# A change to a kernel

A Trainium2 kernel in Tile. Each change is traced through the code before it is run; then its result is given, and at the end why.

## The inputs

From the reference program:

~~~python
D_MODEL = 1024
BATCH = 1
SEQ = 512
DEPTH = 2
CHUNK = 64
Q_BLOCK = 128
N_MEM = 256
N_A_LAYERS = DEPTH // 2
N_B_LAYERS = DEPTH - N_A_LAYERS
EPS = 1e-6
M_HEADS = 4
M_HEAD_DIM = D_MODEL // M_HEADS
M_WIDTH = M_HEADS * M_HEAD_DIM
CONV_W = 4
B_HEADS = 8
QK_NOPE = 128
QK_ROPE = 64
QK_HEAD = QK_NOPE + QK_ROPE
V_HEAD = 128
B_WIDTH = B_HEADS * V_HEAD
Q_LORA = 384
KV_LORA = 256
ROPE_THETA = 10000.0
MEM_HEADS = 4
MEM_HEAD_DIM = 128
MEM_WIDTH = MEM_HEADS * MEM_HEAD_DIM
A_IN = 2 * M_WIDTH + 3 * M_WIDTH + 2 * M_HEADS + 2 * MEM_WIDTH
B_IN = Q_LORA + B_WIDTH + 2 * MEM_WIDTH
A_MIX = M_WIDTH + MEM_WIDTH
B_MIX = B_WIDTH + MEM_WIDTH
kernel_name = "yoco_mlstm_mla_memory_trunk"
~~~

The reference program's inputs, by name, type and shape:

~~~text
x: float32 [1, 512, 1024]
mem: float32 [1, 256, 1024]
positions: int32 [1, 512]
a_norm: float32 [1, 1024]
a_w_in: float32 [1, 1024, 6152]
a_conv_w: float32 [1, 4, 2048]
a_conv_b: float32 [1, 2048]
a_ig_bias: float32 [1, 4]
a_fg_bias: float32 [1, 4]
a_h_norm: float32 [1, 1024]
a_w_out: float32 [1, 1536, 1024]
b_norm: float32 [1, 1024]
b_w_in: float32 [1, 1024, 2432]
b_q_lat_norm: float32 [1, 384]
b_w_q_up: float32 [1, 384, 1536]
b_q_gain: float32 [1, 192]
b_w_out: float32 [1, 1536, 1024]
kv_norm: float32 [1024]
w_kv_a: float32 [1024, 320]
kv_lat_norm: float32 [256]
w_kv_b: float32 [256, 2048]
k_gain: float32 [192]
mem_norm: float32 [1024]
mem_w_kv: float32 [2, 1024, 1024]
mem_q_gain: float32 [2, 128]
mem_k_gain: float32 [2, 128]
~~~

## The kernel

This version passes the check below. Parts that the changes do not touch are left out, as marked.

~~~python
from contextlib import ExitStack
import concourse.bass as bass
import concourse.tile as tile
from concourse import mybir
from concourse._compat import with_exitstack
from concourse.masks import make_identity
F32 = mybir.dt.float32
F32R = mybir.dt.float32r
I32 = mybir.dt.int32
BF16 = mybir.dt.bfloat16
AF = mybir.ActivationFunctionType
ALU = mybir.AluOpType
AX = mybir.AxisListType
P = 128
S = 512
NT = 4
D = 1024
KT = 8
NM = 256
EPS = 1e-6
_PV = {}
_n = 0
for _name, _w in (("an", 8), ("bn", 8), ("kvn", 8), ("mn", 8), ("cw", 64), ("cb", 16), ("hn", 8),
                  ("qlg", 3), ("kvlg", 2), ("mqg", 2), ("mkg", 2), ("qgn", 1), ("kgn", 1), ("gb", 1),
                  ("qgr", 64), ("kgr", 64), ("inv", 32)):
    _PV[_name] = _n
    _n += _w
NPV = _n
NS2 = 7
ROUND = 1.5 * 2.0 ** 23
TURN = (5.112087819725275e-08, 3.2437010161333668e-12, -2.4743378162384033e-05, -1.0299422801979132e-09)
TWO_PI = (6.283203125, -1.7881393432617188e-05, 6.357301909411278e-08)
PI = 3.1415925
def weave(main, side, n=1):
    for _ in main:
        for _ in range(n):
            next(side, None)
    for _ in side:
        pass
def chain(*gens):
    for g in gens:
        yield from g
def drain(g):
    for _ in g:
        pass
@with_exitstack
def trunk(ctx: ExitStack, tc: tile.TileContext, pv_d, pos_d, x_d, memT_d, wmem_d, wg_d, wa_d, woa_d,
          wkva_d, wql_d, wb_d, wkvb_d, wqup_d, wob_d, out_d):
    nc = tc.nc
    V, A, G, PE = nc.vector, nc.scalar, nc.gpsimd, nc.tensor
    cp = ctx.enter_context(tc.tile_pool(name="cp", bufs=1))
    wp = ctx.enter_context(tc.tile_pool(name="wp", bufs=1))
    sp = ctx.enter_context(tc.tile_pool(name="sp", bufs=1))
    dp = ctx.enter_context(tc.tile_pool(name="dp", bufs=1, space=bass.MemoryType.DRAM))
    pp = ctx.enter_context(tc.tile_pool(name="pp", bufs=1, space=bass.MemoryType.PSUM))
    cnt = [0]
    def nm(s):
        cnt[0] += 1
        return f"{s}_{cnt[0]}"
    def st(shape, tag, bufs=1, dt=F32):
        return sp.tile(shape, dt, tag=tag, bufs=bufs, name=nm(tag))
    def tiny(shape, dt=F32):
        return sp.tile(shape, dt, tag="tiny", bufs=40, name=nm("tiny"))
    def s2(shape=(P, 512)):
        return st(list(shape), "s2", NS2)
    def acc(shape=(P, 512)):
        return pp.tile(list(shape), F32, tag="acc", bufs=4, name=nm("acc"))
    def att(shape=(P, 512)):
        return pp.tile(list(shape), F32, tag="att", bufs=2, name=nm("att"))
    def tps(shape=(P, 512)):
        return pp.tile(list(shape), F32, tag="tp", bufs=2, name=nm("tp"))
    pv = cp.tile([P, NPV], F32, name="pv")
    pos = cp.tile([P, NT], I32, name="pos")
    ident = cp.tile([P, P], F32, name="ident")
    mhalf = cp.tile([P, 16], F32, name="mhalf")
    one = cp.tile([P, 1], F32, name="one")
# ... lines 77 to 79 left out
    warm = cp.tile([P, 1], F32, name="warm")
    A.activation(warm, one, AF.Exp)
    def col(name, i=0):
        o = _PV[name] + i
        return pv[:, o:o + 1]
    def split(hi, lo, src, scale=None):
        if scale is None:
            A.activation(hi, src, AF.Copy)
            V.tensor_tensor(out=lo, in0=src, in1=hi.bitcast(F32), op=ALU.subtract)
        else:
            A.activation(hi, src, AF.Identity, scale=scale)
            V.scalar_tensor_tensor(out=lo, in0=src, scalar=scale, in1=hi.bitcast(F32),
                                   op0=ALU.mult, op1=ALU.subtract)
    def load(src, nk, ncol, gain=None, pieces=1):
        n = nk * ncol
        raw = wp.tile([P, 1024], F32, tag="wr", bufs=2, name=nm("wr"))
        hi = wp.tile([P, 1024], F32R, tag="wh", bufs=2, name=nm("wh"))
        lo = wp.tile([P, 1024], F32R, tag="wl", bufs=2, name=nm("wl"))
        nc.sync.dma_start(raw[:, :n], src)
        r3 = raw[:, :n].rearrange("p (k c) -> p k c", k=nk)
        if gain is not None:
            G.tensor_tensor(out=r3, in0=r3, in1=gain.unsqueeze(2).broadcast_to([P, nk, ncol]), op=ALU.mult)
        for i in range(pieces):
            ps_ = slice(i * n // pieces, (i + 1) * n // pieces)
            split(hi[:, ps_], lo[:, ps_], raw[:, ps_])
        return (hi[:, :n].rearrange("p (k c) -> p k c", k=nk), lo[:, :n].rearrange("p (k c) -> p k c", k=nk))
    def prod(items, start, stop):
        left = {}
        for it in items:
            left[id(it[0])] = left.get(id(it[0]), 0) + 1
        seen = set()
        for ps, a_, w_, lhs in items:
            for x in a_:
                PE.matmul(ps, x if lhs else w_[0], w_[0] if lhs else x,
                          start=start and id(ps) not in seen, stop=False)
                seen.add(id(ps))
        for ps, a_, w_, lhs in items:
            left[id(ps)] -= 1
            PE.matmul(ps, a_[0] if lhs else w_[1], w_[1] if lhs else a_[0], start=False,
                      stop=stop and left[id(ps)] == 0)
    def prod_tok(pss, act, w, nk, k0, first, last, done=None):
        n = len(pss)
        step = 1 if last else 2
        for t0 in range(0, n, step):
# ... lines 124 to 127 left out
            if step == 2 or t0 % 2 == 1:
                yield
    def sub(pair, *idx):
        return (pair[0][idx], pair[1][idx])
    def rpow(out, ss, mul, add, n):
        t = tiny([P, n])
        G.tensor_scalar(t, ss, mul, add, op0=ALU.mult, op1=ALU.add)
        G.tensor_tensor(out=out, in0=t, in1=mhalf[:, :n], op=ALU.pow)
    def sqsum(src, accum, scale=1.0):
        j = st([P, 512], "junk", 1, BF16)
        A.activation(j[:, :src.shape[-1]], src, AF.Square, scale=scale, accum_out=accum)
    def proj_T(w, hT, ps):
        for k in range(0, KT, 4):
            prod([(ps, sub(hT, slice(None), j), sub(w, slice(None), j), False) for j in range(k, k + 4)],
                 k == 0, k == 4)
            yield
    def rows(hT, k, t):
        return sub(hT, slice(None), k, slice(t * P, (t + 1) * P))
    def silu2(out, src, t=None):
        t = s2() if t is None else t
        A.activation(t, src, AF.Tanh, scale=0.5)
        V.scalar_tensor_tensor(out=out, in0=t, scalar=1.0, in1=src, op0=ALU.add, op1=ALU.mult)
    rs_mem = cp.tile([P, 2], F32, name="rs_mem")
    gg = cp.tile([P, 3], F32, name="gg")
# ... lines 152 to 170 left out
        def tok(k, t):
            i = (slice(None), k % 4, slice(t * P, (t + 1) * P))
            return his[k // 4][i], los[k // 4][i]
# ... lines 174 to 182 left out
    def mem_kv(l, mT, mkT, mv, preload=None):
        for half in range(2):
# ... lines 185 to 188 left out
            if half == 0:
# ... lines 190 to 199 left out
                for t in range(2):
                    for h in range(4):
                        hs = slice(h * P, (h + 1) * P)
                        V.tensor_scalar(mks[t][:, hs], mks[t][:, hs], r[:, t, h:h + 1], None, op0=ALU.mult)
            else:
                for t in range(2):
                    A.activation(mv[:, t], pss[t], AF.Identity, scale=rs_mem[:, t:t + 1])
                for t in range(2):
                    tp = tps([P, 4, P])
                    for h in range(4):
                        PE.transpose(tp[:, h], mks[t][:, h * P:(h + 1) * P], ident)
                    A.activation(mkT[:, :, t * P:(t + 1) * P], tp, AF.Identity, scale=gg[:, l:l + 1])
    def mem_proj(w_d, hT, gain, tag, mu):
        mq = [st([P, 2, S], tag[0], tag[1]) for _ in range(4)]
        sz = mq[1::2]
        mq = mq[0::2]
        rq = st([P, NT, 4], "rq", 1)
        ss = tiny([P, NT, 4])
        mu.extend((mq, sz, rq))
        pss = [acc() for _ in range(NT)]
        for c in range(4):
            w = load(w_d[c], 2, 512, None if gain is None else pv[:, _PV[gain] + 2 * c:_PV[gain] + 2 * c + 2])
            yield from prod_tok(pss, lambda k, t: rows(hT, k, t), w, 2, 2 * c, c == 0, c == 3)
        qs = []
        for t in range(NT):
            q = s2()
            qs.append(q)
            A.activation(q, pss[t], AF.Copy)
            for h in range(4):
                sqsum(q[:, h * P:(h + 1) * P], ss[:, t, h:h + 1])
        rpow(rq.rearrange("p a b -> p (a b)"), ss.rearrange("p a b -> p (a b)"), 1.0, P * EPS, 16)
        for c in range(4):
            w = load(w_d[4 + c], KT, P, None if gain is None else pv[:, _PV[gain]:_PV[gain] + KT])
            ps = acc()
            yield from proj_T(w, hT, ps)
            silu2(sz[c // 2][:, c % 2], ps)
            tp = tps([P, 4, P])
            for h in range(4):
                PE.transpose(tp[:, h], qs[c][:, h * P:(h + 1) * P], ident)
            for j in range(2):
                V.tensor_copy(mq[j][:, :, c * P:(c + 1) * P], tp[:, 2 * j:2 * j + 2])
            yield
    def softmax_rows(ps, n, rq, ncol):
        mx = tiny([P, n])
        V.tensor_reduce(mx, ps, axis=AX.X, op=ALU.max)
        nb = tiny([P, n])
        V.scalar_tensor_tensor(out=nb, in0=mx, scalar=-1.0, in1=rq, op0=ALU.mult, op1=ALU.mult)
        pr = s2([P, 512])
        p3 = pr[:, :n * ncol].rearrange("p (a b) -> p a b", a=n)
        sm = tiny([P, n])
        for j in range(n):
            A.activation(p3[:, j], ps[:, j], AF.Exp, bias=nb[:, j:j + 1], scale=rq[:, j:j + 1],
                         accum_out=sm[:, j:j + 1])
        V.reciprocal(sm, sm)
        for j in range(n):
            V.tensor_scalar(p3[:, j], p3[:, j], sm[:, j:j + 1], None, op0=ALU.mult)
        return p3
    def gate_out(yT, row, ps, sz):
        y = s2()
        V.scalar_tensor_tensor(out=y, in0=ps, scalar=0.5, in1=sz, op0=ALU.mult, op1=ALU.mult)
        split(yT[0][:, row], yT[1][:, row], y)
    def mem_attn(mu, mkT, mv, yT):
        mq, sz, rq = mu
        prs, pTs = {}, {}
        def scores(h):
            prs[h] = []
            for j in range(2):
                ps = att([P, 2, 256])
                for t in range(2):
                    tt = 2 * j + t
                    PE.matmul(ps[:, t], mq[h // 2][:, h % 2, tt * P:(tt + 1) * P], mkT[:, h], start=True, stop=True)
                prs[h].append(softmax_rows(ps, 2, rq[:, 2 * j:2 * j + 2, h], 256))
        def trans(h):
            pT = st([P, 2, S], "s4", 2)
            for kt in range(2):
                tp = tps()
                for t in range(NT):
                    PE.transpose(tp[:, t * P:(t + 1) * P], prs[h][t // 2][:, t % 2, kt * P:(kt + 1) * P], ident)
                if kt == 0:
                    A.activation(pT[:, kt], tp, AF.Copy)
                else:
                    V.tensor_copy(pT[:, kt], tp)
            pTs[h] = pT
        def values(h):
            ps = att()
            for kt in range(2):
                PE.matmul(ps, mv[:, kt, h * P:(h + 1) * P], pTs[h][:, kt], start=kt == 0, stop=kt == 1)
            gate_out(yT, 8 + h, ps, sz[h // 2][:, h % 2])
        for i in range(6):
            if 0 <= i - 1 < 4:
                trans(i - 1)
            if i < 4:
                scores(i)
            if 0 <= i - 2 < 4:
                values(i - 2)
            yield
    def load_x(src, eng):
        xs = []
        for half in range(2):
            ts = []
            for j in range(2):
                t_ = st([P, 2, 512], "u4", 5)
                eng.dma_start(t_, src[j * 256:(j + 1) * 256, half * 512:(half + 1) * 512]
                              .rearrange("(t p) c -> p t c", p=P))
                ts += [t_[:, 0], t_[:, 1]]
            xs.append(ts)
        return xs
    def out_proj(w_d, yT, done):
        for half in range(2):
            pss = [acc() for _ in range(NT)]
            for c in range(6):
                w = load(w_d[half * 6 + c], 2, 512)
                yield from prod_tok(pss, lambda k, t: rows(yT, (8, 9, 10, 11, 0, 1, 2, 3, 4, 5, 6, 7)[k], t), w, 2, 2 * c,
                                    c == 0, c == 5, lambda t, ps: done(half, t, ps))
    A.dma_start(pv, pv_d)
    A.dma_start(pos, pos_d)
    tabs = cp.tile([P, 4, NT, 64], F32, name="tabs")
    def rope_tables():
# ... lines 318 to 325 left out
        def rnd(out, src, mag=1.0):
            V.tensor_scalar(out, src, ROUND * mag, ROUND * mag, op0=ALU.add, op1=ALU.subtract)
        def tt(out, x, y, op):
            V.tensor_tensor(out=out, in0=x, in1=y, op=op)
        def fma(out, x, c, y):
            V.scalar_tensor_tensor(out=out, in0=x, scalar=c, in1=y, op0=ALU.mult, op1=ALU.add)
# ... lines 332 to 335 left out
        V.tensor_scalar(t1, a0, TURN[0], None, op0=ALU.mult)
# ... lines 337 to 339 left out
        V.tensor_scalar(t1, a1, TURN[2], None, op0=ALU.mult)
# ... lines 341 to 346 left out
        def reduce():
            V.tensor_scalar(t1, r, 0.15915494309189535, None, op0=ALU.mult)
            rnd(t1, t1)
            for c in TWO_PI:
                fma(r, t1, -c, r)
# ... lines 352 to 360 left out
        cs = t2.rearrange("p (a b) -> p a b", a=NT)
        for i, gname in enumerate(("qgr", "kgr")):
            o = _PV[gname]
            g1 = pv[:, o:o + 32].unsqueeze(1).broadcast_to([P, NT, 32])
            g2 = pv[:, o + 32:o + 64].unsqueeze(1).broadcast_to([P, NT, 32])
            tt(tabs[:, 2 * i, :, 0:32], cs, g1, ALU.mult)
            tt(tabs[:, 2 * i, :, 32:64], cs, g2, ALU.mult)
            V.tensor_scalar(a1, t1, -1.0, None, op0=ALU.mult)
            tt(tabs[:, 2 * i + 1, :, 0:32], a1.rearrange("p (a b) -> p a b", a=NT), g2, ALU.mult)
            tt(tabs[:, 2 * i + 1, :, 32:64], sn, g1, ALU.mult)
    def new_mkv():
        return st([P, 4, NM], "mkT"), st([P, 2, 512], "mv")
    V.tensor_tensor(out=gg[:, 0:2], in0=pv[:, _PV["mqg"]:_PV["mqg"] + 2],
                    in1=pv[:, _PV["mkg"]:_PV["mkg"] + 2], op=ALU.mult)
    V.tensor_tensor(out=gg[:, 2:3], in0=col("qgn"), in1=col("kgn"), op=ALU.mult)
    pre = {}
    def early(q):
        if q < 2:
            pre[q] = load(wmem_d[0, q], 2, 512, pieces=2)
    mT, mnorm = load_memT(True, early)
    mkT, mv = new_mkv()
    hT = (st([P, KT, S], "hTh", 1, F32R), st([P, KT, S], "hTl", 1, F32R))
    yT = (st([P, 12, S], "yTh", 1, F32R), st([P, 12, S], "yTl", 1, F32R))
    def x_prep(xs, hT):
        rs = tiny([P, NT])
        sa = tiny([P, 2, NT])
        for half in range(2):
            for t in range(NT):
                if t % 2:
                    j = st([P, 512], "junk", 1, BF16)
                    V.scalar_tensor_tensor(out=j, in0=xs[half][t], scalar=1.0, in1=xs[half][t], op0=ALU.mult,
                                           op1=ALU.mult, accum_out=sa[:, half, t:t + 1])
                else:
                    sqsum(xs[half][t], sa[:, half, t:t + 1])
        V.tensor_tensor(out=sa[:, 0], in0=sa[:, 0], in1=sa[:, 1], op=ALU.add)
        rpow(rs, sa[:, 0], 1.0 / D, EPS, NT)
        for half in range(2):
# ... lines 398 to 410 left out
    for _ in range(3):
        next(kv0)
    mnorm()
    next(xp)
    weave(kv0, xp)
    bcol = cp.tile([P, NT, 4, 4], F32, name="bcol")
    em = cp.tile([P, NT, 4], F32, name="em")
    m4 = st([P, S], "m4")
    def gates():
        w = load(wg_d, KT, 36)
        ps = acc([36, S])
        prod([(ps, sub(hT, slice(None), k), sub(w, slice(None), k), False) for k in range(KT)], True, True)
        gw = st([36, 2, S], "s4", 2)
        fr = gw[32:36, 0]
        e = gw[32:36, 1]
        A.activation(fr, ps[32:36], AF.Identity, bias=pv[32:36, _PV["gb"]:_PV["gb"] + 1])
        A.activation(e, fr, AF.Abs)
        A.activation(e, e, AF.Exp, scale=-1.0)
        A.activation(e, e, AF.Ln, bias=one[32:36])
        lf = s2([4, S])
        V.scalar_tensor_tensor(out=lf, in0=fr, scalar=0.0, in1=e, op0=ALU.min, op1=ALU.subtract)
# ... lines 432 to 437 left out
        V.tensor_tensor_scan(b, mask, lf, 0.0, op0=ALU.mult, op1=ALU.add)
        R = s2([P, S])
        V.memset(R, 0.0)
        V.tensor_tensor(out=R[0:4], in0=ir, in1=b, op=ALU.subtract)
        b3 = b.rearrange("p (a b) -> p a b", a=NT)
        T = tiny([4, 3, 4])
        V.tensor_copy(T[:, 0], b3[:, :, P - 1])
        V.tensor_tensor(out=T[:, 1, 0:3], in0=T[:, 0, 0:3], in1=T[:, 0, 1:4], op=ALU.add)
        V.tensor_tensor(out=T[:, 2, 0:2], in0=T[:, 1, 0:2], in1=T[:, 0, 2:4], op=ALU.add)
# ... lines 447 to 456 left out
        V.scalar_tensor_tensor(out=lf, in0=b, scalar=-1.0, in1=ir, op0=ALU.mult, op1=ALU.subtract)
        V.tensor_scalar(lf, lf, 85.0, None, op0=ALU.min)
        tp = tps([P, NT, P])
# ... lines 460 to 463 left out
        tp = tps([P, NT, 4])
# ... lines 465 to 469 left out
    def a_qk(h):
        i0 = 8 + 20 * (h // 2) + 12 * (h % 2)
        for name in "qk":
            heads[h][name] = st([P, 2, S], "qk", 4)
        for i in range(4):
            w = load(wa_d[i0 + i], KT, P)
            ps = acc()
            yield from proj_T(w, hT, ps)
            j = (8 if i >= 2 else 0) + 2 * h + i % 2
            raw = s2()
            A.activation(raw, ps, AF.Copy)
            u = s2()
            V.tensor_scalar(u, raw, col("cw", 48 + j), col("cb", j), op0=ALU.mult, op1=ALU.add)
            for d in range(1, 4):
                V.scalar_tensor_tensor(out=u[:, d:], in0=raw[:, :S - d], scalar=col("cw", (3 - d) * 16 + j),
                                       in1=u[:, d:], op0=ALU.mult, op1=ALU.add)
            silu2(heads[h]["qk"[i // 2]][:, i % 2], u, raw)
            yield
    def tok_proj(i0, evac):
        pss = [acc() for _ in range(NT)]
        for c in range(4):
            w = load(wa_d[i0 + c], 2, 512)
            yield from prod_tok(pss, lambda k, t: rows(hT, k, t), w, 2, 2 * c, c == 0, c == 3, evac)
    def a_v(pr):
        vs = []
        for j in range(2):
            v = st([P, NT, 258], "v", 2)
            G.memset(v[:, :, 256:258], 1.0)
            heads[2 * pr + j]["v"] = v
            vs.append(v)
        def evac(t, ps):
            for j in range(2):
                A.activation(vs[j][:, t, 0:256], ps[:, j * 256:(j + 1) * 256], AF.Copy)
        return tok_proj(12 + 20 * pr, evac)
    def a_oz(h):
        gt = st([P, NT, 256], ("gt", "z4")[h % 2])
        heads[h]["g"] = gt
        def evac(t, ps):
            th = s2()
            A.activation(th, ps, AF.Tanh, scale=0.5)
            V.scalar_tensor_tensor(out=th[:, 256:], in0=th[:, 256:], scalar=1.0, in1=ps[:, 256:],
                                   op0=ALU.add, op1=ALU.mult)
            V.scalar_tensor_tensor(out=gt[:, t], in0=th[:, :256], scalar=1.0, in1=th[:, 256:],
                                   op0=ALU.add, op1=ALU.mult)
        return tok_proj(8 + 20 * (h // 2) + (8, 16)[h % 2], evac)
    OFF = (0, 512, 896, 1152)
    def blk(c, i):
        o = OFF[c] + (i - c) * P
        return slice(o, o + P)
    def a_attn(h):
        q, k, v, gt = (heads[h][n] for n in "qkvg")
        mb = s2()
        G.partition_broadcast(mb, m4[32 * h:32 * h + 1, :])
        e = st([P, 1280], "e", 1)
        for c in range(NT):
            dg = e[:, blk(c, c)]
            G.tensor_scalar(dg, mb[:, c * P:(c + 1) * P], -1.0, bcol[:, c, 0, h:h + 1], op0=ALU.mult, op1=ALU.add)
            G.affine_select(dg, dg, pattern=[[1, P]], compare_op=ALU.is_ge, fill=-1.0e5, base=0,
                            channel_multiplier=-1)
            A.activation(dg, dg, AF.Exp)
            for i in range(c + 1, NT):
                A.activation(e[:, blk(c, i)], mb[:, i * P:(i + 1) * P], AF.Exp, bias=bcol[:, c, i - c, h:h + 1],
                             scale=-1.0)
        for c in range(NT):
            n = (NT - c) * P
            ps = att()
            for d in range(2):
                PE.matmul(ps[:, :n], k[:, d, c * P:(c + 1) * P], q[:, d, c * P:], start=d == 0, stop=d == 1)
            es = e[:, OFF[c]:OFF[c] + n]
            V.scalar_tensor_tensor(out=es, in0=ps[:, :n], scalar=1.0 / 64.0, in1=es, op0=ALU.mult, op1=ALU.mult)
            if c == 1:
                yield
        yield
        num = st([P, NT, 258], "s4", 2)
        ss = tiny([P, NT])
        for i in range(NT):
            ps = att()
            for c in range(i + 1):
                PE.matmul(ps[:, :258], e[:, blk(c, i)], v[:, c], start=c == 0, stop=c == i)
            A.activation(num[:, i], ps[:, :258], AF.Copy)
            sqsum(num[:, i, 0:256], ss[:, i:i + 1])
            if i == 1:
                yield
        den = tiny([P, NT])
        V.scalar_tensor_tensor(out=den, in0=num[:, :, 256], scalar=-1.0, in1=num[:, :, 256], op0=ALU.mult, op1=ALU.max)
        V.tensor_tensor(out=den, in0=den, in1=em[:, :, h], op=ALU.max)
        V.reciprocal(den, den)
        V.tensor_tensor(out=ss, in0=ss, in1=den, op=ALU.mult)
        V.tensor_tensor(out=ss, in0=ss, in1=den, op=ALU.mult)
        r = tiny([P, NT])
        rpow(r, ss, 1.0 / 256, EPS, NT)
        V.scalar_tensor_tensor(out=r, in0=den, scalar=0.25, in1=r, op0=ALU.mult, op1=ALU.mult)
        for i in range(NT):
            V.scalar_tensor_tensor(out=num[:, i, 0:256], in0=num[:, i, 0:256], scalar=r[:, i:i + 1], in1=gt[:, i],
                                   op0=ALU.mult, op1=ALU.mult)
        yield
        yield
        for d in range(2):
            tp = tps()
            for i in range(NT):
                PE.transpose(tp[:, i * P:(i + 1) * P], num[:, i, d * P:(d + 1) * P], ident)
            row = 2 * h + d
            split(yT[0][:, row], yT[1][:, row], tp, col("hn", row))
        yield
    mu = []
    drain(mem_proj(wa_d, hT, None, ("u4", 5), mu))
    weave(chain(a_qk(0), a_v(0), a_oz(0)), mem_attn(mu, mkT, mv, yT))
    rope_tables()
    weave(chain(a_qk(1), a_oz(1)), a_attn(0))
    weave(chain(a_qk(2), a_v(1), a_oz(2)), a_attn(1))
    weave(chain(a_qk(3), a_oz(3)), a_attn(2))
    x1 = []
    x1_d = dp.tile([S, D], F32, name="x1_d")
    ss1 = cp.tile([P, NT, 2], F32, name="ss1")
    def a_done(half, t, ps):
        V.tensor_tensor(out=x1[half][t], in0=ps, in1=x1[half][t], op=ALU.add)
        sqsum(x1[half][t], ss1[:, t, half:half + 1])
        nc.sync.dma_start(x1_d[t * P:(t + 1) * P, half * 512:(half + 1) * 512], x1[half][t])
    x1.extend(load_x(x_d, nc.sync))
    op = out_proj(woa_d, yT, a_done)
    at = a_attn(3)
    for _ in range(12):
        next(op)
        next(at, None)
    drain(at)
    mT, _ = load_memT(False)
    drain(op)
    mkT, mv = new_mkv()
    kv1 = mem_kv(1, mT, mkT, mv)
    hT = (st([P, KT, S], "hTh", 1, F32R), st([P, KT, S], "hTl", 1, F32R))
    yT = (st([P, 12, S], "yTh", 1, F32R), st([P, 12, S], "yTl", 1, F32R))
    def b_prep():
        for t in range(NT):
            s1 = tiny([P, 1])
            V.tensor_tensor(out=s1, in0=ss1[:, t, 0:1], in1=ss1[:, t, 1:2], op=ALU.add)
            rs = tiny([P, 1])
            rpow(rs, s1, 1.0 / D, EPS, 1)
            for half in range(2):
                xn = s2()
                V.tensor_scalar(xn, x1[half][t], rs, None, op0=ALU.mult)
                tp = tps([P, 4, P])
                for k in range(4):
                    PE.transpose(tp[:, k], xn[:, k * P:(k + 1) * P], ident)
                split(hT[0][:, half * 4:half * 4 + 4, t * P:(t + 1) * P],
                      hT[1][:, half * 4:half * 4 + 4, t * P:(t + 1) * P], tp)
            yield
    weave(kv1, b_prep())
    sspe = cp.tile([P, NT], F32, name="sspe")
    ckT = tuple([t_[:, k] for k in range(2)] for t_ in [st([P, 2, S], "u4", 5, F32R) for _ in range(2)])
    ql = [st([P, 2, S], "u4", 5, F32R) for _ in range(3)]
    qlT = ([ql[0][:, 0], ql[0][:, 1], ql[1][:, 0]], [ql[2][:, 0], ql[2][:, 1], ql[1][:, 1]])
    class Latent:
        def __init__(self, w_d, ncol, gain, n, dstT, gname):
            self.w_d, self.ncol, self.gain, self.n, self.dstT, self.gname = w_d, ncol, gain, n, dstT, gname
        def mm(self):
            self.pss = [acc() for _ in range(NT)]
            for c in range(4):
                w = load(self.w_d[c], 2, self.ncol, pv[:, _PV[self.gain] + 2 * c:_PV[self.gain] + 2 * c + 2])
                yield from prod_tok([ps[:, :self.ncol] for ps in self.pss], lambda k, t: rows(hT, k, t), w, 2, 2 * c,
                                    c == 0, c == 3)
        def evac(self):
            ss = tiny([P, NT])
            self.cs = []
            for t in range(NT):
                c_ = s2()
                self.cs.append(c_)
                A.activation(c_[:, :self.ncol], self.pss[t][:, :self.ncol], AF.Copy)
                sqsum(c_[:, :self.n], ss[:, t:t + 1])
                if self.ncol > self.n:
                    sqsum(c_[:, self.n:self.ncol], sspe[:, t:t + 1])
            r = tiny([P, NT])
            rpow(r, ss, 1.0 / self.n, EPS, NT)
            for t in range(NT):
                c_ = self.cs[t][:, :self.n]
                V.tensor_scalar(c_, c_, r[:, t:t + 1], None, op0=ALU.mult)
        def trans(self):
            for k in range(self.n // P):
                tp = tps()
                for t in range(NT):
                    PE.transpose(tp[:, t * P:(t + 1) * P], self.cs[t][:, k * P:(k + 1) * P], ident)
                split(self.dstT[0][k], self.dstT[1][k], tp, col(self.gname, k))
    lk = Latent(wkva_d, 320, "kvn", 256, ckT, "kvlg")
    lq = Latent(wql_d, 384, "bn", 384, qlT, "qlg")
    def rope(out, src, ti, tmp, tab):
        G.tensor_tensor(out=out, in0=src, in1=tab(2 * ti, 0, 64), op=ALU.mult)
        G.tensor_tensor(out=tmp[..., 0:32], in0=src[..., 32:64], in1=tab(2 * ti + 1, 0, 32), op=ALU.mult)
        G.tensor_tensor(out=tmp[..., 32:64], in0=src[..., 0:32], in1=tab(2 * ti + 1, 32, 64), op=ALU.mult)
        G.tensor_tensor(out=out, in0=out, in1=tmp, op=ALU.add)
    kb = st([P, NT, 64], "m4")
    drain(lk.mm())
    lk.evac()
    for t in range(NT):
        rope(kb[:, t], lk.cs[t][:, 256:320], 1, st([P, 64], "qt", 2), lambda i, a, b, t=t: tabs[:, i, t, a:b])
    drain(lq.mm())
    lk.trans()
    lq.evac()
    mu = []
    mp = mem_proj(wb_d, hT, "bn", ("qk", 4), mu)
    for _ in range(4):
        next(mp)
    lq.trans()
    drain(mp)
    pairs = {}
    def lat(c, k, t):
        return c[0][k][:, t * P:(t + 1) * P], c[1][k][:, t * P:(t + 1) * P]
    def b_z(p, c):
        sz = pairs[p]["z"]
        w = load(wb_d[8 + 2 * p + c], KT, P, pv[:, _PV["bn"]:_PV["bn"] + KT])
        ps = acc()
        yield from proj_T(w, hT, ps)
        silu2(sz[:, c], ps)
        yield
    def b_kv(p):
        d = pairs.setdefault(p, {})
        kns = st([P, NT, 256], "s4", 2)
        krs = s2([P, NT, P])
        d["v"] = vt = st([P, NT, 256], ("gt", "mkT")[p % 2])
        d["rr"] = st([P, 2, S], "v", 2)
        d["z"] = st([P, 2, S], ("z4", "mv")[p % 2])
        d["ks"] = kns, krs
        w = load(wkvb_d[p], 2, 512)
        for t in range(NT):
            ps = acc()
            prod([(ps, lat(ckT, k, t), sub(w, slice(None), k), True) for k in range(2)], True, True)
            V.tensor_copy(kns[:, t], ps[:, 0:256])
            A.activation(vt[:, t], ps[:, 256:512], AF.Copy)
            ss = tiny([P, 2])
            for h in range(2):
                sqsum(kns[:, t, h * P:(h + 1) * P], ss[:, h:h + 1])
            V.tensor_scalar(ss, ss, sspe[:, t:t + 1], None, op0=ALU.add)
            r2 = tiny([P, 2])
            rpow(r2, ss, 1.0 / 192, EPS, 2)
            for h in range(2):
                hs = slice(h * P, (h + 1) * P)
                V.tensor_scalar(kns[:, t, hs], kns[:, t, hs], r2[:, h:h + 1], None, op0=ALU.mult)
                G.tensor_scalar(krs[:, t, h * 64:(h + 1) * 64], kb[:, t], r2[:, h:h + 1], None, op0=ALU.mult)
            yield
    def b_kvT(p):
        d = pairs[p]
        kns, krs = d["ks"]
        d["kn"] = kn = st([P, 2, S], "qk", 4)
        for h in range(2):
            tp = tps()
            for t in range(NT):
                PE.transpose(tp[:, t * P:(t + 1) * P], kns[:, t, h * P:(h + 1) * P], ident)
            A.activation(kn[:, h], tp, AF.Identity, scale=gg[:, 2:3])
        tp = tps()
        for t in range(NT):
            PE.transpose(tp[:, t * P:(t + 1) * P], krs[:, t], ident)
        V.tensor_copy(d["rr"][:, 0], tp)
    def b_q(p):
        d = pairs[p]
        d["rq"] = rqp = st([P, NT, 2], "rqp", 2)
        w = load(wqup_d[p][:, 0:768], 2, 384), load(wqup_d[p][:, 768:1152], 1, 384)
        qns = st([P, NT, 256], "s4", 2)
        qrs = s2([P, NT, P])
        d["qs"] = qns, qrs
        ssq = tiny([P, NT, 2])
        for t in range(NT):
            ps = acc([P, 384])
            prod([(ps, lat(qlT, k, t), sub(w[k // 2], slice(None), k % 2), True) for k in range(3)], True, True)
            p3 = ps.rearrange("p (a b) -> p a b", a=2)
            V.tensor_copy(qns[:, t].rearrange("p (a b) -> p a b", a=2), p3[:, :, 0:P])
            qx = st([P, 2, 64], "qx", 2)
            A.activation(qx, p3[:, :, P:192], AF.Copy)
            for h in range(2):
                sqsum(p3[:, h], ssq[:, t, h:h + 1])
            rope(qrs[:, t].rearrange("p (a b) -> p a b", a=2), qx, 0, st([P, 2, 64], "qt", 2),
                 lambda i, a, b, t=t: tabs[:, i, t, a:b].unsqueeze(1).broadcast_to([P, 2, b - a]))
            yield
        rpow(rqp.rearrange("p a b -> p (a b)"), ssq.rearrange("p a b -> p (a b)"), 1.0, 192 * EPS, 8)
    def b_qT(p):
        d = pairs[p]
        qns, qrs = d["qs"]
        d["qn"] = qn = st([P, 2, S], "qk", 4)
        for h in range(2):
            tp = tps()
            for t in range(NT):
                PE.transpose(tp[:, t * P:(t + 1) * P], qns[:, t, h * P:(h + 1) * P], ident)
            V.tensor_copy(qn[:, h], tp)
        tp = tps()
        for t in range(NT):
            PE.transpose(tp[:, t * P:(t + 1) * P], qrs[:, t], ident)
        V.tensor_copy(d["rr"][:, 1], tp)
    def b_attn(p):
        kn, qn, rr, vt, sz, rqp = (pairs[p][n] for n in ("kn", "qn", "rr", "v", "z", "rq"))
        prs, pTs = {}, {}
        def scores(h, i):
            hr = slice(h * 64, (h + 1) * 64)
            n = (i + 1) * P
            qs = slice(i * P, (i + 1) * P)
            ps = att()
            PE.matmul(ps[:, :n], qn[:, h, qs], kn[:, h, :n], start=True, stop=False)
            PE.matmul(ps[:, :n], rr[hr, 1, qs], rr[hr, 0, :n], start=False, stop=True)
            V.memset(ps[0:64, n - 64:n], -1.0e30)
            prs[h, i] = softmax_rows(ps[:, :n].rearrange("p (a b) -> p a b", a=1), 1, rqp[:, i, h:h + 1], n)
        def trans(h, i):
            if i == 0:
                pTs[h] = st([P, 1280], "e", 1)
            tp = tps([P, NT, P])
            for c in range(i + 1):
                PE.transpose(tp[:, c], prs[h, i][:, 0, c * P:(c + 1) * P], ident)
            o = i * (i + 1) // 2
            dst = pTs[h].rearrange("p (a b) -> p a b", b=P)[:, o:o + i + 1]
            if i % 2:
                A.activation(dst, tp[:, :i + 1], AF.Copy)
            else:
                V.tensor_copy(dst, tp[:, :i + 1])
        def values(h):
            ps = att()
            for i in range(NT):
                for c in range(i + 1):
                    o = (i * (i + 1) // 2 + c) * P
                    PE.matmul(ps[:, i * P:(i + 1) * P], vt[:, c, h * P:(h + 1) * P], pTs[h][:, o:o + P],
                              start=c == 0, stop=c == i)
            gate_out(yT, 2 * p + h, ps, sz[:, h])
        units = [(h, i) for h in range(2) for i in (3, 2, 1, 0)]
        units = [(h, i) for h in range(2) for i in range(NT)]
        lag = 2
        for n in range(len(units) + lag + 1):
            if n < len(units):
                scores(*units[n])
            if 0 <= n - lag < len(units):
                trans(*units[n - lag])
            m = n - lag - 1
            if m >= 0 and m % 4 == 3:
                values(m // 4)
            yield
    def b_pair(p):
        yield from b_kv(p)
        z = b_z(p, 0)
        yield next(z)
        b_kvT(p)
        yield from z
        yield from b_q(p)
        z = b_z(p, 1)
        yield next(z)
        b_qT(p)
        yield from z
    weave(b_pair(0), mem_attn(mu, mkT, mv, yT))
    for p in range(1, 4):
        weave(b_pair(p), b_attn(p - 1))
    x1 = load_x(x1_d, nc.sync)
    def b_done(half, t, ps):
        o = s2()
        V.tensor_tensor(out=o, in0=ps, in1=x1[half][t], op=ALU.add)
        A.dma_start(out_d[t * P:(t + 1) * P, half * 512:(half + 1) * 512], o)
    weave(out_proj(wob_d, yT, b_done), b_attn(3), 2)
_OUTS = [((1, S, D), 'float32')]
def _pack(i):
    import numpy as np
    def c(a):
        return np.ascontiguousarray(a)
    def cols(v):
        v = np.asarray(v, dtype=np.float32).reshape(-1, P)
        return v.T
    def chunk(w, k0, nk, c0, nc_):
        b = w[k0 * P:(k0 + nk) * P, c0:c0 + nc_].reshape(nk, P, nc_)
        return b.transpose(1, 0, 2).reshape(P, nk * nc_)
# ... lines 829 to 834 left out
    def rep(v):
        return np.broadcast_to(v, (P, v.shape[0]))
# ... lines 837 to 845 left out
    r["x"] = c(f["x"][0])
    r["memT"] = c(f["mem"][0].T.reshape(KT, P, NM).transpose(1, 0, 2))
    r["wmem"] = c(np.stack([np.stack([chunk(f["mem_w_kv"][l], 2 * k, 2, half * 512, 512)
                                      for half in range(2) for k in range(4)]) for l in range(2)]))
    wa = f["a_w_in"][0]
    gp = np.zeros((D, 36), np.float32)
    gp[:, 0:4] = wa[:, 5120:5124]
    gp[:, 32:36] = wa[:, 5124:5128]
    r["wg"] = c(chunk(gp, 0, KT, 0, 36))
    ch = [chunk(wa, 2 * k, 2, 5128, 512) for k in range(4)]
    ch += [chunk(wa, 0, KT, 5640 + t * P, P) for t in range(4)]
    def qk(h):
        return [chunk(wa, 0, KT, base + h * 256 + t * P, P) for base in (0, 1024) for t in range(2)]
    def oz(h):
        w = np.concatenate([wa[:, 3072 + h * 256:3328 + h * 256], wa[:, 4096 + h * 256:4352 + h * 256]], axis=1)
        return [chunk(w, 2 * k, 2, 0, 512) for k in range(4)]
    for pr in range(2):
# ... lines 863 to 866 left out
    def wout(w):
        return c(np.stack([chunk(w, (8, 10, 0, 2, 4, 6)[cc], 2, half * 512, 512)
                           for half in range(2) for cc in range(6)]))
# ... lines 870 to 884 left out
def kernel(**inputs):
# ... lines 886 to 893 left out
    for name in ("pv", "pos", "x", "memT", "wmem", "wg", "wa", "woa", "wkva", "wql", "wb", "wkvb", "wqup",
# ... lines 895 to 897 left out
        args.append(nc.dram_tensor(f"in_{name}_dram", a.shape, _mybir.dt.from_np(a.dtype), kind="ExternalInput").ap())
    args.append(nc.dram_tensor("out_0_dram", (S, D), _mybir.dt.from_np(_np.dtype("float32")),
# ... lines 900 to 905 left out
~~~

## The check

Each version is built for the chip and then run in the instruction-level simulator with its race detector on. The run must end, and the outputs must be finite and agree with the reference within bounds. A version can fail by a data race, a semaphore race, a deadlock, NaN or inf, wrong values, a read of memory that it has not written, or a refusal by the build. The simulator fills memory that was never written with NaN and refuses most reads of bytes that still belong to an earlier tile. Tile gives a tile its slot at its first write; tiles of one tag take their slots in the order in which the code first writes them, while other ready work may be reordered; a deadlock over slots is found when the kernel is built. The race detector takes semaphore waits and drains, with what follows from them, as order. Queue order serves between TensorE's matmuls and transposes, except in the row-tile case below; on another engine it does not order a compute instruction's write after an earlier compute instruction's read, whatever the distance. It also counts as data races, when nothing orders them, two engines on one PSUM bank and 32-partition quadrant, reads included; two matmuls from different row tiles of one tiling mode into one bank and quadrant; and two Pool instructions in which different Q7 cores both read or both write the same 16 partitions, the cores being counted from each operand's start partition. A wait on an engine's compute instruction covers its earlier compute instructions. Most reads of SBUF or PSUM bytes last written under another tensor's name are refused, padding included.

## Change 1, to the kernel above

~~~diff
--- before.py
+++ after.py
@@ -26,14 +26,14 @@
     _PV[_name] = _n
     _n += _w
 NPV = _n
-NS2 = 7
+NS2 = 6
 ROUND = 1.5 * 2.0 ** 23
 TURN = (5.112087819725275e-08, 3.2437010161333668e-12, -2.4743378162384033e-05, -1.0299422801979132e-09)
 TWO_PI = (6.283203125, -1.7881393432617188e-05, 6.357301909411278e-08)
 PI = 3.1415925
-def weave(main, side, n=1):
-    for _ in main:
-        for _ in range(n):
+def weave(main, side, n=1, skip=0):
+    for i, _ in enumerate(main):
+        for _ in range(n if i >= skip else 0):
             next(side, None)
     for _ in side:
         pass
@@ -203,16 +203,16 @@
                         V.tensor_scalar(mks[t][:, hs], mks[t][:, hs], r[:, t, h:h + 1], None, op0=ALU.mult)
             else:
                 for t in range(2):
-                    A.activation(mv[:, t], pss[t], AF.Identity, scale=rs_mem[:, t:t + 1])
+                    split(mv[0][:, t], mv[1][:, t], pss[t], rs_mem[:, t:t + 1])
                 for t in range(2):
                     tp = tps([P, 4, P])
                     for h in range(4):
                         PE.transpose(tp[:, h], mks[t][:, h * P:(h + 1) * P], ident)
-                    A.activation(mkT[:, :, t * P:(t + 1) * P], tp, AF.Identity, scale=gg[:, l:l + 1])
+                    ts_ = slice(t * P, (t + 1) * P)
+                    split(mkT[0][:, :, ts_], mkT[1][:, :, ts_], tp, gg[:, l:l + 1])
     def mem_proj(w_d, hT, gain, tag, mu):
-        mq = [st([P, 2, S], tag[0], tag[1]) for _ in range(4)]
-        sz = mq[1::2]
-        mq = mq[0::2]
+        mq = [(st([P, 2, S], *tag[0], F32R), st([P, 2, S], *tag[1], F32R)) for _ in range(2)]
+        sz = [st([P, 2, S], *tag[0]) for _ in range(2)]
         rq = st([P, NT, 4], "rq", 1)
         ss = tiny([P, NT, 4])
         mu.extend((mq, sz, rq))
@@ -237,7 +237,7 @@
             for h in range(4):
                 PE.transpose(tp[:, h], qs[c][:, h * P:(h + 1) * P], ident)
             for j in range(2):
-                V.tensor_copy(mq[j][:, :, c * P:(c + 1) * P], tp[:, 2 * j:2 * j + 2])
+                split(mq[j][0][:, :, c * P:(c + 1) * P], mq[j][1][:, :, c * P:(c + 1) * P], tp[:, 2 * j:2 * j + 2])
             yield
     def softmax_rows(ps, n, rq, ncol):
         mx = tiny([P, n])
@@ -267,23 +267,21 @@
                 ps = att([P, 2, 256])
                 for t in range(2):
                     tt = 2 * j + t
-                    PE.matmul(ps[:, t], mq[h // 2][:, h % 2, tt * P:(tt + 1) * P], mkT[:, h], start=True, stop=True)
+                    prod([(ps[:, t], sub(mq[h // 2], slice(None), h % 2, slice(tt * P, (tt + 1) * P)),
+                           sub(mkT, slice(None), h), True)], True, True)
                 prs[h].append(softmax_rows(ps, 2, rq[:, 2 * j:2 * j + 2, h], 256))
         def trans(h):
-            pT = st([P, 2, S], "s4", 2)
+            pT = st([P, 2, S], "s4", 2, F32R), st([P, 2, S], ("gt", "z4")[h % 2], 1, F32R)
             for kt in range(2):
                 tp = tps()
                 for t in range(NT):
                     PE.transpose(tp[:, t * P:(t + 1) * P], prs[h][t // 2][:, t % 2, kt * P:(kt + 1) * P], ident)
-                if kt == 0:
-                    A.activation(pT[:, kt], tp, AF.Copy)
-                else:
-                    V.tensor_copy(pT[:, kt], tp)
+                split(pT[0][:, kt], pT[1][:, kt], tp)
             pTs[h] = pT
         def values(h):
             ps = att()
-            for kt in range(2):
-                PE.matmul(ps, mv[:, kt, h * P:(h + 1) * P], pTs[h][:, kt], start=kt == 0, stop=kt == 1)
+            prod([(ps, sub(pTs[h], slice(None), kt), sub(mv, slice(None), kt, slice(h * P, (h + 1) * P)), False)
+                  for kt in range(2)], True, True)
             gate_out(yT, 8 + h, ps, sz[h // 2][:, h % 2])
         for i in range(6):
             if 0 <= i - 1 < 4:
@@ -369,7 +367,8 @@
             tt(tabs[:, 2 * i + 1, :, 0:32], a1.rearrange("p (a b) -> p a b", a=NT), g2, ALU.mult)
             tt(tabs[:, 2 * i + 1, :, 32:64], sn, g1, ALU.mult)
     def new_mkv():
-        return st([P, 4, NM], "mkT"), st([P, 2, 512], "mv")
+        return ((st([P, 4, NM], "mkT", 1, F32R), st([P, 4, NM], "v", 2, F32R)),
+                (st([P, 2, 512], "mv", 1, F32R), st([P, 2, 512], "v", 2, F32R)))
     V.tensor_tensor(out=gg[:, 0:2], in0=pv[:, _PV["mqg"]:_PV["mqg"] + 2],
                     in1=pv[:, _PV["mkg"]:_PV["mkg"] + 2], op=ALU.mult)
     V.tensor_tensor(out=gg[:, 2:3], in0=col("qgn"), in1=col("kgn"), op=ALU.mult)
@@ -387,7 +386,7 @@
         for half in range(2):
             for t in range(NT):
                 if t % 2:
-                    j = st([P, 512], "junk", 1, BF16)
+                    j = st([P, 512], "m4", 1, BF16)
                     V.scalar_tensor_tensor(out=j, in0=xs[half][t], scalar=1.0, in1=xs[half][t], op0=ALU.mult,
                                            op1=ALU.mult, accum_out=sa[:, half, t:t + 1])
                 else:
@@ -493,14 +492,14 @@
     def a_v(pr):
         vs = []
         for j in range(2):
-            v = st([P, NT, 258], "v", 2)
-            G.memset(v[:, :, 256:258], 1.0)
+            v = st([P, NT, 258], "v", 2, F32R), st([P, NT, 256], "u4", 5, F32R)
+            G.memset(v[0][:, :, 256:258].bitcast(F32), 1.0)
             heads[2 * pr + j]["v"] = v
             vs.append(v)
         def evac(t, ps):
             for j in range(2):
-                A.activation(vs[j][:, t, 0:256], ps[:, j * 256:(j + 1) * 256], AF.Copy)
-        return tok_proj(12 + 20 * pr, evac)
+                split(vs[j][0][:, t, 0:256], vs[j][1][:, t], ps[:, j * 256:(j + 1) * 256])
+        yield from tok_proj(12 + 20 * pr, evac)
     def a_oz(h):
         gt = st([P, NT, 256], ("gt", "z4")[h % 2])
         heads[h]["g"] = gt
@@ -511,7 +510,7 @@
                                    op0=ALU.add, op1=ALU.mult)
             V.scalar_tensor_tensor(out=gt[:, t], in0=th[:, :256], scalar=1.0, in1=th[:, 256:],
                                    op0=ALU.add, op1=ALU.mult)
-        return tok_proj(8 + 20 * (h // 2) + (8, 16)[h % 2], evac)
+        yield from tok_proj(8 + 20 * (h // 2) + (8, 16)[h % 2], evac)
     OFF = (0, 512, 896, 1152)
     def blk(c, i):
         o = OFF[c] + (i - c) * P
@@ -520,23 +519,28 @@
         q, k, v, gt = (heads[h][n] for n in "qkvg")
         mb = s2()
         G.partition_broadcast(mb, m4[32 * h:32 * h + 1, :])
-        e = st([P, 1280], "e", 1)
-        for c in range(NT):
-            dg = e[:, blk(c, c)]
-            G.tensor_scalar(dg, mb[:, c * P:(c + 1) * P], -1.0, bcol[:, c, 0, h:h + 1], op0=ALU.mult, op1=ALU.add)
-            G.affine_select(dg, dg, pattern=[[1, P]], compare_op=ALU.is_ge, fill=-1.0e5, base=0,
-                            channel_multiplier=-1)
-            A.activation(dg, dg, AF.Exp)
-            for i in range(c + 1, NT):
-                A.activation(e[:, blk(c, i)], mb[:, i * P:(i + 1) * P], AF.Exp, bias=bcol[:, c, i - c, h:h + 1],
-                             scale=-1.0)
+        ph = st([P, 1280], "e", 1, F32R)
+        pl = st([P, 896], "u4", 5, F32R), st([P, 384], "u4", 5, F32R)
+        def low(c, i):
+            o = blk(c, i).start - (0 if c < 2 else 896)
+            return pl[c // 2][:, o:o + P]
         for c in range(NT):
             n = (NT - c) * P
+            e = s2()
+            G.tensor_scalar(e[:, :P], mb[:, c * P:(c + 1) * P], -1.0, bcol[:, c, 0, h:h + 1], op0=ALU.mult, op1=ALU.add)
+            G.affine_select(e[:, :P], e[:, :P], pattern=[[1, P]], compare_op=ALU.is_ge, fill=-1.0e5, base=0,
+                            channel_multiplier=-1)
+            A.activation(e[:, :P], e[:, :P], AF.Exp)
+            for i in range(c + 1, NT):
+                A.activation(e[:, (i - c) * P:(i - c + 1) * P], mb[:, i * P:(i + 1) * P], AF.Exp,
+                             bias=bcol[:, c, i - c, h:h + 1], scale=-1.0)
             ps = att()
             for d in range(2):
                 PE.matmul(ps[:, :n], k[:, d, c * P:(c + 1) * P], q[:, d, c * P:], start=d == 0, stop=d == 1)
-            es = e[:, OFF[c]:OFF[c] + n]
-            V.scalar_tensor_tensor(out=es, in0=ps[:, :n], scalar=1.0 / 64.0, in1=es, op0=ALU.mult, op1=ALU.mult)
+            V.scalar_tensor_tensor(out=e[:, :n], in0=ps[:, :n], scalar=1.0 / 64.0, in1=e[:, :n], op0=ALU.mult,
+                                   op1=ALU.mult)
+            o = OFF[c] - (0 if c < 2 else 896)
+            split(ph[:, OFF[c]:OFF[c] + n], pl[c // 2][:, o:o + n], e[:, :n])
             if c == 1:
                 yield
         yield
@@ -545,7 +549,9 @@
         for i in range(NT):
             ps = att()
             for c in range(i + 1):
-                PE.matmul(ps[:, :258], e[:, blk(c, i)], v[:, c], start=c == 0, stop=c == i)
+                PE.matmul(ps[:, :258], ph[:, blk(c, i)], v[0][:, c], start=c == 0, stop=False)
+                PE.matmul(ps[:, :258], low(c, i), v[0][:, c], start=False, stop=False)
+                PE.matmul(ps[:, :256], ph[:, blk(c, i)], v[1][:, c], start=False, stop=c == i)
             A.activation(num[:, i], ps[:, :258], AF.Copy)
             sqsum(num[:, i, 0:256], ss[:, i:i + 1])
             if i == 1:
@@ -572,7 +578,7 @@
             split(yT[0][:, row], yT[1][:, row], tp, col("hn", row))
         yield
     mu = []
-    drain(mem_proj(wa_d, hT, None, ("u4", 5), mu))
+    drain(mem_proj(wa_d, hT, None, (("u4", 5), ("qk", 4)), mu))
     weave(chain(a_qk(0), a_v(0), a_oz(0)), mem_attn(mu, mkT, mv, yT))
     rope_tables()
     weave(chain(a_qk(1), a_oz(1)), a_attn(0))
@@ -585,12 +591,14 @@
         V.tensor_tensor(out=x1[half][t], in0=ps, in1=x1[half][t], op=ALU.add)
         sqsum(x1[half][t], ss1[:, t, half:half + 1])
         nc.sync.dma_start(x1_d[t * P:(t + 1) * P, half * 512:(half + 1) * 512], x1[half][t])
-    x1.extend(load_x(x_d, nc.sync))
     op = out_proj(woa_d, yT, a_done)
     at = a_attn(3)
-    for _ in range(12):
+    next(at)
+    for i in range(12):
         next(op)
         next(at, None)
+        if i == 3:
+            x1.extend(load_x(x_d, nc.sync))
     drain(at)
     mT, _ = load_memT(False)
     drain(op)
@@ -615,9 +623,12 @@
             yield
     weave(kv1, b_prep())
     sspe = cp.tile([P, NT], F32, name="sspe")
-    ckT = tuple([t_[:, k] for k in range(2)] for t_ in [st([P, 2, S], "u4", 5, F32R) for _ in range(2)])
-    ql = [st([P, 2, S], "u4", 5, F32R) for _ in range(3)]
-    qlT = ([ql[0][:, 0], ql[0][:, 1], ql[1][:, 0]], [ql[2][:, 0], ql[2][:, 1], ql[1][:, 1]])
+    ckT, qlT = [], []
+    def new_lat(n):
+        ts = [st([P, 2, S], "u4", 5, F32R) for _ in range(n)]
+        if n == 2:
+            return [[t_[:, k] for k in range(2)] for t_ in ts]
+        return [[ts[0][:, 0], ts[0][:, 1], ts[1][:, 0]], [ts[2][:, 0], ts[2][:, 1], ts[1][:, 1]]]
     class Latent:
         def __init__(self, w_d, ncol, gain, n, dstT, gname):
             self.w_d, self.ncol, self.gain, self.n, self.dstT, self.gname = w_d, ncol, gain, n, dstT, gname
@@ -643,6 +654,7 @@
                 c_ = self.cs[t][:, :self.n]
                 V.tensor_scalar(c_, c_, r[:, t:t + 1], None, op0=ALU.mult)
         def trans(self):
+            self.dstT.extend(new_lat(self.n // P))
             for k in range(self.n // P):
                 tp = tps()
                 for t in range(NT):
@@ -656,19 +668,22 @@
         G.tensor_tensor(out=tmp[..., 32:64], in0=src[..., 0:32], in1=tab(2 * ti + 1, 32, 64), op=ALU.mult)
         G.tensor_tensor(out=out, in0=out, in1=tmp, op=ALU.add)
     kb = st([P, NT, 64], "m4")
-    drain(lk.mm())
-    lk.evac()
-    for t in range(NT):
-        rope(kb[:, t], lk.cs[t][:, 256:320], 1, st([P, 64], "qt", 2), lambda i, a, b, t=t: tabs[:, i, t, a:b])
-    drain(lq.mm())
-    lk.trans()
-    lq.evac()
+    kl = cp.tile([P, 2, S], F32R, name="kl")
+    G.memset(kl[64:128, 0].bitcast(F32), 0.0)
+    G.memset(kl[0:64, 1].bitcast(F32), 0.0)
+    def latents():
+        yield from lk.mm()
+        lk.evac()
+        for t in range(NT):
+            rope(kb[:, t], lk.cs[t][:, 256:320], 1, st([P, 64], "qt", 2), lambda i, a, b, t=t: tabs[:, i, t, a:b])
+        yield from lq.mm()
+        lk.trans()
+        lq.evac()
+        yield
+        lq.trans()
     mu = []
-    mp = mem_proj(wb_d, hT, "bn", ("qk", 4), mu)
-    for _ in range(4):
-        next(mp)
-    lq.trans()
-    drain(mp)
+    drain(mem_proj(wb_d, hT, "bn", (("qk", 4), ("u4", 5)), mu))
+    weave(latents(), mem_attn(mu, mkT, mv, yT))
     pairs = {}
     def lat(c, k, t):
         return c[0][k][:, t * P:(t + 1) * P], c[1][k][:, t * P:(t + 1) * P]
@@ -684,7 +699,6 @@
         kns = st([P, NT, 256], "s4", 2)
         krs = s2([P, NT, P])
         d["v"] = vt = st([P, NT, 256], ("gt", "mkT")[p % 2])
-        d["rr"] = st([P, 2, S], "v", 2)
         d["z"] = st([P, 2, S], ("z4", "mv")[p % 2])
         d["ks"] = kns, krs
         w = load(wkvb_d[p], 2, 512)
@@ -707,16 +721,21 @@
     def b_kvT(p):
         d = pairs[p]
         kns, krs = d["ks"]
-        d["kn"] = kn = st([P, 2, S], "qk", 4)
+        d["kn"] = kn = st([P, 2, S], "qk", 4, F32R), st([P, 2, S], "qk", 4, F32R)
+        d["kh"] = kh = st([P, 2, S], "v", 2, F32R)
         for h in range(2):
             tp = tps()
             for t in range(NT):
                 PE.transpose(tp[:, t * P:(t + 1) * P], kns[:, t, h * P:(h + 1) * P], ident)
-            A.activation(kn[:, h], tp, AF.Identity, scale=gg[:, 2:3])
+            split(kn[0][:, h], kn[1][:, h], tp, gg[:, 2:3])
         tp = tps()
         for t in range(NT):
             PE.transpose(tp[:, t * P:(t + 1) * P], krs[:, t], ident)
-        V.tensor_copy(d["rr"][:, 0], tp)
+        for h in range(2):
+            hs = slice(h * 64, (h + 1) * 64)
+            A.activation(kh[hs, h], tp[hs], AF.Copy)
+            V.tensor_copy(kh[64 - h * 64:128 - h * 64, h], tp[hs])
+            V.tensor_tensor(out=kl[hs, h], in0=tp[hs], in1=kh[hs, h].bitcast(F32), op=ALU.subtract)
     def b_q(p):
         d = pairs[p]
         d["rq"] = rqp = st([P, NT, 2], "rqp", 2)
@@ -741,26 +760,32 @@
     def b_qT(p):
         d = pairs[p]
         qns, qrs = d["qs"]
-        d["qn"] = qn = st([P, 2, S], "qk", 4)
+        d["qn"] = qn = st([P, 2, S], "qk", 4, F32R), st([P, 2, S], "qk", 4, F32R)
+        d["qr"] = qr = st([P, 2, S], "v", 2, F32R)
         for h in range(2):
             tp = tps()
             for t in range(NT):
                 PE.transpose(tp[:, t * P:(t + 1) * P], qns[:, t, h * P:(h + 1) * P], ident)
-            V.tensor_copy(qn[:, h], tp)
+            split(qn[0][:, h], qn[1][:, h], tp)
         tp = tps()
         for t in range(NT):
             PE.transpose(tp[:, t * P:(t + 1) * P], qrs[:, t], ident)
-        V.tensor_copy(d["rr"][:, 1], tp)
+        for h in range(2):
+            hs = slice(h * 64, (h + 1) * 64)
+            A.activation(qr[hs, h], tp[hs], AF.Copy)
+            V.tensor_tensor(out=qr[64 - h * 64:128 - h * 64, h], in0=tp[hs], in1=qr[hs, h].bitcast(F32),
+                            op=ALU.subtract)
     def b_attn(p):
-        kn, qn, rr, vt, sz, rqp = (pairs[p][n] for n in ("kn", "qn", "rr", "v", "z", "rq"))
+        kn, qn, kh, qr, vt, sz, rqp = (pairs[p][n] for n in ("kn", "qn", "kh", "qr", "v", "z", "rq"))
         prs, pTs = {}, {}
         def scores(h, i):
-            hr = slice(h * 64, (h + 1) * 64)
             n = (i + 1) * P
+            m = max(n, 256)
             qs = slice(i * P, (i + 1) * P)
-            ps = att()
-            PE.matmul(ps[:, :n], qn[:, h, qs], kn[:, h, :n], start=True, stop=False)
-            PE.matmul(ps[:, :n], rr[hr, 1, qs], rr[hr, 0, :n], start=False, stop=True)
+            ps = acc() if p < 3 and i % 2 else att()
+            prod([(ps[:, :m], sub(qn, slice(None), h, qs), sub(kn, slice(None), h, slice(0, m)), True)], True, False)
+            PE.matmul(ps[:, :m], qr[:, h, qs], kh[:, h, :m], start=False, stop=False)
+            PE.matmul(ps[:, :m], qr[:, h, qs], kl[:, h, :m], start=False, stop=True)
             V.memset(ps[0:64, n - 64:n], -1.0e30)
             prs[h, i] = softmax_rows(ps[:, :n].rearrange("p (a b) -> p a b", a=1), 1, rqp[:, i, h:h + 1], n)
         def trans(h, i):
@@ -797,18 +822,16 @@
             yield
     def b_pair(p):
         yield from b_kv(p)
-        z = b_z(p, 0)
-        yield next(z)
-        b_kvT(p)
-        yield from z
+        yield from b_z(p, 0)
         yield from b_q(p)
         z = b_z(p, 1)
         yield next(z)
+        b_kvT(p)
         b_qT(p)
         yield from z
-    weave(b_pair(0), mem_attn(mu, mkT, mv, yT))
+    drain(b_pair(0))
     for p in range(1, 4):
-        weave(b_pair(p), b_attn(p - 1))
+        weave(b_pair(p), b_attn(p - 1), 1, 3)
     x1 = load_x(x1_d, nc.sync)
     def b_done(half, t, ps):
         o = s2()
~~~

### Trace

1. The hunks in order.
- `NS2` goes 7 to 6, and `weave` gains `skip`.
- `mem_kv`: `mv` and `mkT` become hi/lo pairs through `split`.
- `mem_proj`: `mq` is split, with tags passed as a pair.
- `mem_attn`: products run through `prod`, and the low half of `pT` sits in `gt`/`z4`.
- `new_mkv`: low halves in `v`. `x_prep`: `junk` becomes `m4`.
- `a_v`, `a_oz`: lazy generators, with the low half of `v` in `u4`.
- `a_attn`: `e` is per chunk in `s2`; `ph` is in `e`, `pl` in `u4`.
- `load_x(x_d)` moves to `i == 3`.
- Latents are allocated inside `trans`. A new `cp` tile `kl` arrives; `latents()` is woven with `mem_attn`.
- `b_kvT`, `b_qT`: `kn`, `qn` in `qk`; `kh`, `qr` in `v`. `scores` uses four or more F32R matmuls and sometimes `acc`.
- `b_pair` runs `b_kvT` later, with weave skip 3.

2. Space, per partition, from the printed tags.
- Weights 24576, `s2` 12288, `hT` 32768, `yT` 49152, `u4` 20480, `qk` 16384: 155648.
- `v` 8256, `e` 5120, `s4` 8256, the four 4096-byte tags 16384: 193664.
- `m4` 2048, `junk` 1024, `rq`/`rqp` 128, `qt`/`qx` 2048, `tiny` about 2560: 201472.
- `cp`: `pv` 1184, `ident` 512, `tabs` 4096, `kl` 4096, the rest about 608: 10496.

The total is 211968, against about 212992 (the Trainium skill's SBUF page: 224 KiB less 16 KiB). About 1024 bytes remain. With seven `s2` slots it would not fit, which explains the drop to 6. A tag used only in a left-out line could still matter; none is seen.

3. Do six `s2` slots suffice?
- `mem_proj` holds four `qs` and one `t`: 5.
- In `a_attn`, `mb` lives through c=3 and each `e` dies at its `split`; with `raw` and `u` that is about 4.
- `b_pair` holds `krs`, `qrs` and a momentary `t`. `b_attn` holds at most 3 `pr`, and 2 across a yield. Peak 5.
- `latents`: `lk.mm()` yields 8 times, so the six `mem_attn` steps end before `lk.evac()` writes its four tiles.

The printed users fit. `gates`, `rope_tables`, `mem_kv` and `load_memT` are partly left out, so their counts stay unknown.

4. `u4`, five slots. Phase A: `mq` hi 2 and `sz` 2. `a_qk(0)` has 4×3 = 12 yields, so `mem_attn` is finished before the lazy `a_v(0)` begins. Then head lows 2 and `pl` 2: 4. `a_v(1)` likewise starts after the six yields of `a_attn(1)`. For `a_attn(3)`, the early `next(at)` and four more bring it past both value loops by `i == 3`, so `load_x` finds `pl` and `v[1]` finished. `x1` is first used by `a_done` at the eleventh `next(op)`, i=10, and is filled by then. Head 3 writes `yT` rows 6 and 7 on the sixth `next(at)`, and `out_proj` reads them at c=5. Phase B: `mq` lows 2, then `ckT` 2 plus `qlT` 3 makes exactly 5, after `mem_attn` ends.

5. `qk`, four slots, with `kn` and `qn` taking all four per pair. Does pair p write `kn` while `b_attn(p-1)` still needs its own? Yields before `b_kvT`: `b_kv` 4, `b_z` 3, `b_q` 4, one of `z`: 12, i=0..11. With skip 3, the side advances at i=3..11, nine times, n=0..8. Scores occupy n=0..7. So every read of `kn`, `qn`, `kh`, `qr` and `kl` precedes `b_kvT(p)` in the code. The other two yields of `z` give n=9 and n=10, where `values(1)` runs. `kh` and `qr` fill the two `v` slots under the same order.

6. `s4`: `kns` now lives until `b_kvT`, and `qns` beside it, two slots. `mem_attn` holds `pT` of h-1 and h, two. The low halves alternate `gt` and `z4`: `trans(2)` is at step 3, `values(0)` at step 2. The lazy `a_oz(0)` takes `gt` only afterwards. `m4` serves `x_prep`, then `gates`, then `kb`, in turn.

7. Rope halves. For h=0, `kh[0:64,0]` and `kh[64:128,0]` both hold k hi; `qr` holds q hi in 0:64 and q lo in 64:128; `kl[0:64,0]` holds k lo and `kl[64:128,0]` zero. The first product gives hi·hi plus lo·hi, the second hi·lo. For h=1 the halves swap, and the memset covers `kl[0:64, 1]`. All 128 partitions are written before a read. Each subtraction takes one PSUM and one SBUF input, as the PSUM page allows. ScalarE and VectorE both read `tp` without data dependence; Tile orders same-bank accesses within a tensor.

8. `a_attn` offsets: c=2 gives 896-896=0, c=3 gives 256, ending at 384, the width of `pl[1]`. `low(2,3)` is 128, inside. Accumulation starts over 258 columns; the low `v` adds to 256, so the matmul with the final stop omits columns 256 and 257. Is that sum open when read? The PSUM page says `last_mm` changes nothing and allows a synchronised mid-group read, so on a chip its value is complete. Column 256 of `v[0]` is memset to 1.0, exact.

9. `scores` with i=0: m=256, `kn` columns 0:256 are written, and softmax reads only `n`=128. In `mem_attn`, two groups share a bank, but `prod` for t=0 ends before t=1 starts, and Tile keeps TensorE order within a bank. For `values`, `id(ps)` is the same object for both kt, so start occurs once.

10. F32R operands pair with F32R in every new matmul: `mq`/`mkT`, `mv`/`pT`, `ph`/`v`, `pl`/`v`, `qn`/`kn`, `qr`/`kh`/`kl`. The memsets go through `bitcast(F32)` under the same tile. `acc` in `scores` is limited to p<3, so `out_proj` with its four banks does not compete.

11. No printed line leads to a failure. The riskiest new access is `b_kvT(p)` reusing `qk` slots and overwriting `kl`; the count of nine side steps against eight scores closes it. Residual risk is the small space margin and `NS2 = 6` in left-out users. The forecast is a pass.

Verdict before the run: it passes the check (chance of passing: 75 in 100).

### Result

The version passed the check.

## Why change 1 passed

A near version deadlocked:

~~~text
DeadlockException: Deadlock detected!
Tile u4_564_3201 (needed by I-3217, InstTensorTensor from kernel.py::88) is waiting for a slot of tag 'u4' of pool 'sp' (bufs=5); all of that tag's slots are held by u4_386_2146, u4_551_3168, u4_552_3170, u4_553_3172, u4_554_3174.
Tile att_583_3318 (needed by I-3319, InstMatmult from kernel.py::560) is waiting for a slot of tag 'att' of pool 'pp' (bufs=2); all of that tag's slots are held by att_579_3289, att_581_3296.
Tile wh_624_3575 (needed by I-3578, InstActivation from kernel.py::87) is waiting for a slot of tag 'wh' of pool 'wp' (bufs=2); all of that tag's slots are held by wh_602_3467, wh_621_3545.
[cut]
~~~

From that version to this one (the hunks that bear on the fault; 8 others are left out):

~~~diff
--- before.py
+++ after.py
@@ -600,10 +592,12 @@
         sqsum(x1[half][t], ss1[:, t, half:half + 1])
         nc.sync.dma_start(x1_d[t * P:(t + 1) * P, half * 512:(half + 1) * 512], x1[half][t])
-    x1.extend(load_x(x_d, nc.sync))
     op = out_proj(woa_d, yT, a_done)
     at = a_attn(3)
-    for _ in range(12):
+    next(at)
+    for i in range(12):
         next(op)
         next(at, None)
+        if i == 3:
+            x1.extend(load_x(x_d, nc.sync))
     drain(at)
     mT, _ = load_memT(False)
~~~

The tightest place is tag `u4` (five slots) around `a_attn(3)`. Head 3's low `v` half takes one slot and its `pl` pair two; `load_x(x_d, ...)` wants four more, seven in all.

In the near version `x1.extend(load_x(x_d, nc.sync))` stood before `op` and `at`. Its message fits: `u4_551` to `u4_554` are likely the four x tiles, `u4_386` likely head 3's low `v`, and `u4_564`, needed by an InstTensorTensor, likely `pl[0]`, first written by the subtract in `split`. The x tiles stay held until `a_done` and later `b_prep` have used them. `a_done` needs `yT` rows 6 and 7, which come from the attention waiting for `pl`: a cycle. The waits for `att` and `wh` are likely consequences.

Here the load follows `if i == 3:`. By then `at` has been advanced five times; the fourth finishes the loop that reads `low(c, i)` and `v[1]`. In the code the x tiles' first writes therefore come after those reads, and the work that frees the slots does not need x. `a_done` first runs in the eleventh `next(op)`, so `x1` is filled in time.

The rule, stated with the check: a tile gets its slot at its first write, and one tag's tiles are first written in code order. The cycle itself comes from the code.

On a chip. No chip run of this version is shown, and a pass in the simulator leaves that open.

The trace in hindsight. The forecast was right. Step 4 decided it: its slot counts, "the early `next(at)` and four more", the eleventh `next(op)` and the sixth `next(at)` for rows 6 and 7 all recount correctly. Step 11 ranks `qk` and `kl` as riskiest, whereas the near version broke at `u4`, which step 4 had closed. Step 2's sum, with tiles padded to 32 bytes, gives 211968 and leaves about 900. Step 5's nine side steps against eight scores also hold. Steps 2 and 3 rested partly on left-out lines; the pass settles that the space and the six `s2` slots suffice in this build.

To carry over. When a change gives new tiles to a shared tag, count its slots at each first write, and, where they do not suffice for all the tiles held together, check that a prefetch into that tag is first written after the tag's tiles on which its own release depends.
